# Pool queue of the expert phase: how semaphore waits are held ahead of the indirect gathers and the scatter-adds

A Trainium2 kernel in raw Bass, reviewed for correctness before it was run.

## The reference

~~~python
import jax, jax.numpy as jnp
from jax import lax
import numpy as np
D_MODEL = 1024
BATCH = 1
SEQ = 256
DEPTH = 1
DEC_BATCH = 1
DEC_SEQ = 1024
PAST_LEN = 128
H_RET = 4
DK_RET = 128
DV_RET = 128
RET_CHUNK = 128
H_HG = 4
DK_HG = 128
DV_HG = 128
HG_CHUNK = 64
N_EXPERTS = 16
CAPACITY_FACTOR = 2
D_EXPERT = 2048
ROPE_BASE = 10000.0
NORM_EPS = 1e-6
RET_QK = H_RET * DK_RET
RET_V = H_RET * DV_RET
HG_K = H_HG * DK_HG
HG_V = H_HG * DV_HG
COL_SIZES = [RET_QK, RET_QK, RET_V, RET_V, HG_K, HG_V, HG_K, HG_K, HG_V, D_MODEL, D_MODEL]
D_IN = int(sum(COL_SIZES))
kernel_name = "hybrid_bidir_retention_hgrn2_ec_moe"
def rms_norm(x, g):
    xf = x.astype(jnp.float32)
    y = xf * lax.rsqrt(jnp.mean(xf * xf, axis=-1, keepdims=True) + NORM_EPS)
    return (y * g.astype(jnp.float32)).astype(x.dtype)
def split_cols(u):
    offs = np.cumsum(COL_SIZES)[:-1].tolist()
    return jnp.split(u, offs, axis=-1)
def heads(t, n_heads):
    return t.reshape(t.shape[0], t.shape[1], n_heads, -1)
def flip_seq(t):
    return jnp.flip(t, axis=1)
def to_chunks(t, c):
    b, s, h, d = t.shape
    return t.reshape(b, s // c, c, h, d).transpose(0, 3, 1, 2, 4)
def from_chunks(t):
    b, h, n, c, d = t.shape
    return t.transpose(0, 2, 3, 1, 4).reshape(b, n * c, h, d)
def rotary(x):
    s, hd = x.shape[1], x.shape[-1]
    half = hd // 2
    inv = 1.0 / (ROPE_BASE ** (jnp.arange(half, dtype=jnp.float32) / half))
    ang = jnp.arange(s, dtype=jnp.float32)[:, None] * inv[None, :]
    cos = jnp.cos(ang)[None, :, None, :]
    sin = jnp.sin(ang)[None, :, None, :]
    x1, x2 = x[..., :half], x[..., half:]
    return jnp.concatenate([x1 * cos - x2 * sin, x1 * sin + x2 * cos], axis=-1)
def head_layer_norm(y, g):
    mu = jnp.mean(y, axis=-1, keepdims=True)
    yc = y - mu
    yn = yc * lax.rsqrt(jnp.mean(yc * yc, axis=-1, keepdims=True) + NORM_EPS)
    return yn.reshape(y.shape[0], y.shape[1], -1) * g.astype(jnp.float32)
def head_rms_norm(y, g):
    yn = y * lax.rsqrt(jnp.mean(y * y, axis=-1, keepdims=True) + NORM_EPS)
    return yn.reshape(y.shape[0], y.shape[1], -1) * g.astype(jnp.float32)
def retention_dir(q, k, v, log_gamma, strict):
    c = q.shape[3]
    pos = jnp.arange(c, dtype=jnp.float32)
    diff = pos[:, None] - pos[None, :]
    mask = (diff > 0) if strict else (diff >= 0)
    decay = jnp.where(mask[None], jnp.exp(log_gamma[:, None, None] * jnp.maximum(diff, 0.0)[None]), 0.0)
    scores = jnp.einsum('bhnid,bhnjd->bhnij', q, k) * decay[None, :, None]
    intra = jnp.einsum('bhnij,bhnjv->bhniv', scores, v)
    lg = log_gamma[:, None]
    k_dec = k * jnp.exp(lg * (c - 1 - pos))[None, :, None, :, None]
    t_chunk = jnp.einsum('bhnjd,bhnjv->nbhdv', k_dec, v)
    g_c = jnp.exp(log_gamma * c)[None, :, None, None]
    def step(r, t_n):
        return g_c * r + t_n, r
    _, r_prev = lax.scan(step, jnp.zeros_like(t_chunk[0]), t_chunk)
    q_dec = q * jnp.exp(lg * (pos + 1.0))[None, :, None, :, None]
    cross = jnp.einsum('bhnid,nbhdv->bhniv', q_dec, r_prev)
    return intra + cross
def retention_mixer(q, k, v, g, gn_w):
    qf = rotary(heads(q, H_RET).astype(jnp.float32))
    kf = rotary(heads(k, H_RET).astype(jnp.float32)) * (DK_RET ** -0.5)
    vf = heads(v, H_RET).astype(jnp.float32)
    log_gamma = jnp.log(1.0 - jnp.power(2.0, -5.0 - jnp.arange(H_RET, dtype=jnp.float32)))
    def run(qq, kk, vv, strict):
        return from_chunks(retention_dir(to_chunks(qq, RET_CHUNK), to_chunks(kk, RET_CHUNK),
                                         to_chunks(vv, RET_CHUNK), log_gamma, strict))
    y = run(qf, kf, vf, False) + flip_seq(run(flip_seq(qf), flip_seq(kf), flip_seq(vf), True))
    out = head_layer_norm(y, gn_w) * jax.nn.silu(g.astype(jnp.float32))
    return out.astype(q.dtype)
def gated_chunk_dir(q, k, v, logf):
    c = q.shape[3]
    causal = jnp.tril(jnp.ones((c, c), dtype=bool))
    def step(s, inp):
        qc, kc, vc, lfc = inp
        b = jnp.cumsum(lfc, axis=2)
        diff = b[:, :, :, None, :] - b[:, :, None, :, :]
        w = jnp.where(causal[:, :, None], jnp.exp(jnp.minimum(diff, 0.0)), 0.0)
        a = jnp.einsum('bhijd,bhjd->bhij', w * qc[:, :, :, None, :], kc)
        intra = jnp.einsum('bhij,bhjv->bhiv', a, vc)
        inter = jnp.einsum('bhid,bhdv->bhiv', qc * jnp.exp(b), s)
        b_last = b[:, :, -1:, :]
        s_new = jnp.exp(b_last[:, :, 0, :])[..., None] * s + jnp.einsum('bhjd,bhjv->bhdv', kc * jnp.exp(b_last - b), vc)
        return s_new, intra + inter
    mv = lambda t: jnp.moveaxis(t, 2, 0)
    bsz, h = q.shape[0], q.shape[1]
    s0 = jnp.zeros((bsz, h, q.shape[-1], v.shape[-1]), jnp.float32)
    _, o = lax.scan(step, s0, (mv(q), mv(k), mv(v), mv(logf)))
    return jnp.moveaxis(o, 0, 2)
def hgrn2_mixer(q, i, zf_fwd, zf_bwd, g, lb, gn_w):
    qf = heads(q, H_HG).astype(jnp.float32)
    inp = heads(i, H_HG).astype(jnp.float32)
    lbh = lb.reshape(H_HG, DK_HG)
    def log_forget(z):
        zf = heads(z, H_HG).astype(jnp.float32)
        return jnp.logaddexp(jnp.log(lbh), jnp.log1p(-lbh) + jax.nn.log_sigmoid(zf))
    def run(qq, ii, lf):
        kk = -jnp.expm1(lf)
        o = gated_chunk_dir(to_chunks(qq, HG_CHUNK), to_chunks(kk, HG_CHUNK),
                            to_chunks(ii, HG_CHUNK), to_chunks(lf, HG_CHUNK))
        return from_chunks(o)
    y = run(qf, inp, log_forget(zf_fwd)) + flip_seq(run(flip_seq(qf), flip_seq(inp), flip_seq(log_forget(zf_bwd))))
    out = head_rms_norm(y, gn_w) * jax.nn.silu(g.astype(jnp.float32))
    return out.astype(q.dtype)
def expert_choice_ffn(h, w_router, w_gate, w_up, w_down):
    bsz, s, d = h.shape
    t = h.reshape(bsz * s, d)
    n_tok = bsz * s
    cap = CAPACITY_FACTOR * n_tok // N_EXPERTS
    aff = jax.nn.softmax((t @ w_router).astype(jnp.float32), axis=-1)
    gate, idx = lax.top_k(aff.T, cap)
    xe = t[idx]
    a = jnp.einsum('ecd,edf->ecf', xe, w_gate)
    u = jnp.einsum('ecd,edf->ecf', xe, w_up)
    ye = jnp.einsum('ecf,efd->ecd', jax.nn.silu(a) * u, w_down)
    ye = ye * gate[..., None].astype(ye.dtype)
    out = jnp.zeros_like(t).at[idx.reshape(-1)].add(ye.reshape(-1, d))
    return out.reshape(bsz, s, d)
def encoder_layer(x, c, w_ada, b_ada, g_pre1, g_post1, w_in, gn_ret, gn_hg, lb, w_br_ret, w_br_hg,
                  w_out, g_pre2, g_post2, w_router, w_gate, w_up, w_down):
    mod = jax.nn.silu(c) @ w_ada + b_ada
    sh1, sc1, ga1, sh2, sc2, ga2 = jnp.split(mod[:, None, :], 6, axis=-1)
    h = rms_norm(x, g_pre1) * (1.0 + sc1) + sh1
    u = h @ w_in
    qr, kr, vr, gr, qh, ih, ffh, fbh, gh, za, zb = split_cols(u)
    y_ret = retention_mixer(qr, kr, vr, gr, gn_ret)
    y_hg = hgrn2_mixer(qh, ih, ffh, fbh, gh, lb, gn_hg)
    merged = jax.nn.sigmoid(za) * (y_ret @ w_br_ret) + jax.nn.sigmoid(zb) * (y_hg @ w_br_hg)
    x = x + ga1 * rms_norm(merged @ w_out, g_post1)
    h2 = rms_norm(x, g_pre2) * (1.0 + sc2) + sh2
    x = x + ga2 * rms_norm(expert_choice_ffn(h2, w_router, w_gate, w_up, w_down), g_post2)
    return x
def setup_inputs(seed: int = 0) -> dict:
    key = jax.random.key(seed)
    ks = jax.random.split(key, 24)
    nrm = lambda k, shape, scale: jax.random.normal(k, shape, jnp.float32) * scale
    gain = lambda k, shape: 1.0 + 0.01 * jax.random.normal(k, shape, jnp.float32)
    L, D = DEPTH, D_MODEL
    return {
        "x_prompt": nrm(ks[0], (BATCH, SEQ, D), 1.0),
        "x_sample": nrm(ks[1], (DEC_BATCH, DEC_SEQ, D), 1.0),
        "c_prompt": nrm(ks[2], (BATCH, D), 1.0),
        "c_sample": nrm(ks[3], (DEC_BATCH, D), 1.0),
        "w_ada": nrm(ks[4], (L, D, 6 * D), 0.5 * D ** -0.5),
        "b_ada": nrm(ks[5], (L, 6 * D), 0.01),
        "g_pre1": gain(ks[6], (L, D)),
        "g_post1": gain(ks[7], (L, D)),
        "w_in": nrm(ks[8], (L, D, D_IN), D ** -0.5),
        "gn_ret": gain(ks[9], (L, RET_V)),
        "gn_hg": gain(ks[10], (L, HG_V)),
        "lb_logits": nrm(ks[11], (L + 1, HG_K), 0.5),
        "w_br_ret": nrm(ks[12], (L, RET_V, D), RET_V ** -0.5),
        "w_br_hg": nrm(ks[13], (L, HG_V, D), HG_V ** -0.5),
        "w_out": nrm(ks[14], (L, D, D), D ** -0.5),
        "g_pre2": gain(ks[15], (L, D)),
        "g_post2": gain(ks[16], (L, D)),
        "w_router": nrm(ks[17], (L, D, N_EXPERTS), D ** -0.5),
        "w_gate": nrm(ks[18], (L, N_EXPERTS, D, D_EXPERT), D ** -0.5),
        "w_up": nrm(ks[19], (L, N_EXPERTS, D, D_EXPERT), D ** -0.5),
        "w_down": nrm(ks[20], (L, N_EXPERTS, D_EXPERT, D), D_EXPERT ** -0.5),
    }
def reference(x_prompt, x_sample, c_prompt, c_sample, w_ada, b_ada, g_pre1, g_post1, w_in, gn_ret, gn_hg,
              lb_logits, w_br_ret, w_br_hg, w_out, g_pre2, g_post2, w_router, w_gate, w_up, w_down):
    lower_bounds = jnp.cumsum(jax.nn.softmax(lb_logits.astype(jnp.float32), axis=0), axis=0)
    xp, xs = x_prompt, x_sample
    for l in range(DEPTH):
        params = (w_ada[l], b_ada[l], g_pre1[l], g_post1[l], w_in[l], gn_ret[l], gn_hg[l], lower_bounds[l],
                  w_br_ret[l], w_br_hg[l], w_out[l], g_pre2[l], g_post2[l], w_router[l], w_gate[l], w_up[l], w_down[l])
        xp = encoder_layer(xp, c_prompt, *params)
        xs = encoder_layer(xs, c_sample, *params)
    return (xp, xs)
_drawn_inputs = setup_inputs
def setup_inputs(seed=0):
    import zlib
    import numpy as np
    out = dict(_drawn_inputs(seed))
    spreads = {}
    factors = {'g_pre1': 2.843,
     'g_post1': 3.163,
     'gn_ret': 6.272,
     'gn_hg': 5.029,
     'g_pre2': 2.682,
     'g_post2': 8.0}
    for name, (base, spread) in spreads.items():
        noise = np.random.default_rng([zlib.crc32(name.encode()), seed]).standard_normal(out[name].shape)
        drawn = base * np.exp(spread * noise) if base else spread * noise
        out[name] = __import__('jax').numpy.asarray(drawn.astype(out[name].dtype))
    for name, factor in factors.items():
        out[name] = (out[name] * factor).astype(out[name].dtype)
    return out
~~~

## The kernel before

This version passed the check below.

Parts that the change does not touch are left out, as marked.

~~~python
from contextlib import ExitStack
import numpy as np
import concourse.bass as bass
from concourse import mybir
F32 = mybir.dt.float32
U32 = mybir.dt.uint32
U8 = mybir.dt.uint8
ALU = mybir.AluOpType
ACT = mybir.ActivationFunctionType
AX_X = mybir.AxisListType.X
P = 128
D = 1024
KC = D // P
SEQS = (256, 1024)
NTOK = sum(SEQS)
NT = NTOK // P
TILE_GROUP = [0 if t < SEQS[0] // P else 1 for t in range(NT)]
FIRST_TILE = [TILE_GROUP.index(g) for g in range(2)]
LAST_TILE = [NT - 1 - TILE_GROUP[::-1].index(g) for g in range(2)]
HEADS = 4
NCOLG = 9
QR, KR, VR, GR, QH, IH, FF, FB, GH = range(NCOLG)
LEVELS = (64, 32, 16, 8, 4)
EPS = 1e-6
LOG_FORGET_MIN = -20.0
NE = 16
DE = 2048
CAPS = tuple(2 * s // NE for s in SEQS)
CAPT = sum(CAPS)
BLKS = [(0, 512), (512, 512), (1024, 256)]
TGRP = [(0, 4), (4, 4), (8, 2)]
# ... lines 32 to 65 left out
def phase_modulation(nc, t):
    with ExitStack() as ctx:
        sb = lambda n, s, d=F32: ctx.enter_context(nc.sbuf_tensor(n, s, d))
        sem = lambda n: ctx.enter_context(nc.semaphore(n))
# ... lines 70 to 75 left out
        NW = 2
# ... lines 77 to 87 left out
        ps_mod = [ctx.enter_context(nc.psum_tensor(f"ps_mod{i}", [P, 512], F32)) for i in range(2)]
        ps_col = ctx.enter_context(nc.psum_tensor("ps_col", [P, 512], F32))
        ps_x = [ctx.enter_context(nc.psum_tensor(f"ps_x{i}", [P, 512], F32)) for i in range(4)]
# ... lines 91 to 94 left out
        s_xt, s_xact, s_xdve = sem("m_xt"), sem("m_xact"), sem("m_xdve")
        s_rows, s_gate, s_gsb, s_lb = sem("m_rows"), sem("m_gate"), sem("m_gsb"), sem("m_lb")
        s_gstore = sem("m_gstore")
        NSMALL = 13
        NJ = 6 * D // 512
        EARLY = 4
        w_ada = t.w_ada[0].rearrange("(p k) n -> p k n", k=KC)
        def evacuate(eng, u):
# ... lines 103 to 105 left out
            for c in range(4):
# ... lines 107 to 111 left out
                else:
                    ins = eng.tensor_scalar(dst, src, a, b, ALU.mult, ALU.add)
            ins.then_inc(s_xact if u % 2 == 0 else s_xdve, 1)
        block = ctx.enter_context(nc.Block())
# ... lines 116 to 144 left out
        def _(pe):
# ... lines 146 to 177 left out
            columns([(2, 3), (3, 4)])
            pe.wait_ge(s_rows, 2)
            for n in range(8):
                v, g, hf = n // 4, n // 2 % 2, n % 2
# ... lines 182 to 210 left out
        def _(dve):
            dve.wait_ge(s_small, 16 * NSMALL)
            dve.tensor_sub(lb_diff[:], lb_cols[:, 0], lb_cols[:, 1]).then_inc(s_lb, 1)
            dve.wait_ge(s_ss, NT)
            dve.tensor_scalar(rstd[:], ssum[:], 1.0 / D, EPS, ALU.mult, ALU.add)
            dve.drain()
            dve.reciprocal(rstd[:], rstd[:]).then_inc(s_var, 1)
# ... lines 218 to 225 left out
            dve.tensor_copy(t.head_cols[:, :, 0], lb_low[:])
            dve.tensor_scalar(t.head_cols[:, :, 1], lb_low[:], -1.0, 1.0, ALU.mult, ALU.add)
            dve.tensor_copy(t.head_cols[:, :, 2], gn_cols[:, 0])
            dve.tensor_copy(t.head_cols[:, :, 3], gn_cols[:, 1])
            def rows(j):
                dve.wait_ge(s_mod, j + 1)
                dve.tensor_tensor(mod[:, j * 512:(j + 1) * 512], ps_mod[j % 2][0:2, :],
                                  mod[:, j * 512:(j + 1) * 512], ALU.add).then_inc(s_modsb, 1)
            def scale_shift(n, scale, shift, v):
                dve.wait_ge(s_col, n + 1)
# ... lines 236 to 238 left out
                dve.scalar_tensor_tensor(out=scale, in0=sc, scalar=1.0,
                                         in1=pre_cols[:, n].unsqueeze(2).to_broadcast([P, KC, 2]),
                                         op0=ALU.add, op1=ALU.mult)
                dve.drain()
                dve.sem_inc(s_cols, 1)
# ... lines 244 to 251 left out
            for n, v in enumerate((2, 5)):
                dve.tensor_tensor(gate_rows[:, n], mod[:, v * D:(v + 1) * D], post[:, n], ALU.mult).then_inc(s_rows, 1)
            for n in range(8):
                v, g, hf = n // 4, n // 2 % 2, n % 2
                dve.wait_ge(s_gate, n + 1)
                dve.tensor_copy(gates[:, v, g, hf * 512:(hf + 1) * 512], ps_mod[n % 2][:]).then_inc(s_gsb, 1)
def phase_heads(nc, t):
    with ExitStack() as ctx:
        sb = lambda n, s, d=F32: ctx.enter_context(nc.sbuf_tensor(n, s, d))
        psum = lambda n: ctx.enter_context(nc.psum_tensor(n, [P, 512], F32))
        names = []
        def sem(n):
            names.append(ctx.enter_context(nc.semaphore("h_" + n)))
# ... lines 265 to 327 left out
        NHG = len(units)
# ... lines 329 to 334 left out
        NI = len(items)
        def s_units_before(i):
            return 3 * max(0, i - 4)
        SU_HSTATE = 3 * (NI - 4)
        SU_RSCORE = SU_HSTATE + 4
        SU_RSTATE = SU_RSCORE + 3
# ... lines 341 to 380 left out
        with nc.Fori(0, HEADS) as n:
            with nc.Block() as block:
# ... lines 383 to 603 left out
                def _(pool):
# ... lines 605 to 610 left out
                    for tl in range(NT):
# ... lines 612 to 617 left out
                        pool.tensor_tensor(o[:, :, 0], mc[:, :, 0], ms[:, :, 1], ALU.subtract)
                        pool.tensor_tensor(o[:, :, 1], ms[:, :, 0], mc[:, :, 1], ALU.add).then_inc(s_rot, 1)
                @block.vector
                def _(dve):
# ... lines 622 to 630 left out
                    for d in range(2):
                        dve.wait_ge(s_lnc, d + 1)
                        dve.wait_ge(s_ln, 2)
                        for tl in range(NT):
                            row = logf[:, d, tl, 1:129]
                            dve.tensor_tensor_scan(row, ones[:], row, 0.0, ALU.mult, ALU.add)
                    dve.drain()
                    def gate(u, m0, b):
# ... lines 639 to 698 left out
                    def mask(i):
# ... lines 700 to 707 left out
                        for g in range(3):
# ... lines 709 to 713 left out
                            if kind == "leaf":
# ... lines 715 to 717 left out
                                else:
                                    tv = tmp[:, 0:m * P].rearrange("p (t x) -> p t x", x=P)
                                    dve.tensor_tensor(tv, src, msk, ALU.mult).then_inc(s_sfree, 1)
                                    dve.drain()
                                    dve.tensor_tensor(dst, dst, tv, ALU.add)
                                    dve.drain()
                            else:
# ... lines 725 to 758 left out
                    def chain(su0, st, decay):
                        for k in range(4):
# ... lines 761 to 764 left out
                            for x, tl in enumerate(part):
# ... lines 766 to 769 left out
                                else:
                                    dve.scalar_tensor_tensor(out=st[:, d, to], in0=st[:, d, tl], scalar=decay(d, tl),
                                                             in1=src, op0=ALU.mult, op1=ALU.add)
                                dve.drain()
                            dve.sem_inc(s_sfree, 1)
# ... lines 775 to 801 left out
                    dve.drain()
                    dve.tensor_tensor(rstd[:, 0], rstd[:, 0], mv[:, 0, :, 1], ALU.add)
                    dve.tensor_copy(rstd[:, 1], mv[:, 1, :, 1])
                    dve.drain()
                    dve.tensor_scalar(rstd[:], rstd[:], EPS, None, ALU.add)
                    dve.drain()
                    dve.reciprocal(rstd[:], rstd[:]).then_inc(s_rec, 1)
# ... lines 809 to 834 left out
def phase_merge(nc, t):
    with ExitStack() as ctx:
        sb = lambda n, s, d=F32: ctx.enter_context(nc.sbuf_tensor(n, s, d))
        sem = lambda n: ctx.enter_context(nc.semaphore("g_" + n))
# ... lines 839 to 843 left out
        ps = [[ctx.enter_context(nc.psum_tensor(f"ps_g{i}{k}", [P, 512], F32)) for k in range(4)] for i in range(2)]
        s_y, s_mm, s_sig, s_free, s_part, s_add = (sem(n) for n in ("y", "mm", "sig", "free", "part", "add"))
        s_w = [sem(f"w{i}") for i in range(2)]
        ZA = NCOLG * HEADS * P
        w_zv = t.w_in[0][:, ZA:ZA + 2 * D].rearrange("(c p) (z o x) -> z o p c x", p=P, z=2, o=KC)
        w_bv = [w[0].rearrange("(h p) (o x) -> o p h x", p=P, o=KC) for w in (t.w_br_ret, t.w_br_hg)]
        UN = 6
# ... lines 851 to 909 left out
        def _(pool):
            pool.sem_inc(s_add, 2)
            with pool.Fori(0, KC // 2) as i:
                for u in range(UN):
                    o, m = BLKS[u % 3]
                    pool.wait_ge(s_part, i * UN + (u + 1))
                    pool.tensor_tensor(t.mergedT[:, i * 2 + u // 3, o:o + m], part[:, u % 2, 0, 0:m],
                                       part[:, u % 2, 1, 0:m], ALU.add).then_inc(s_add, 1)
def phase_residual(nc, t):
    with ExitStack() as ctx:
        sb = lambda n, s, d=F32: ctx.enter_context(nc.sbuf_tensor(n, s, d))
        sem = lambda n: ctx.enter_context(nc.semaphore("r_" + n))
        psum = lambda n: ctx.enter_context(nc.psum_tensor(n, [P, 512], F32))
# ... lines 923 to 979 left out
        def _(pool):
            pool.memset(zero[:], 0.0).then_inc(s["zero"], 1)
            for tl in range(NT):
                pool.wait_ge(s["scaled"], tl + 1)
                pool.wait_ge(s_x[tl % 3], 16 * (tl // 3 + 1))
                pool.tensor_tensor(x1[:, tl % 3], x1[:, tl % 3], x[:, tl % 3], ALU.add).then_inc(s["x1"], 1)
        @block.tensor
        def _(pe):
# ... lines 988 to 1022 left out
            for tl in range(NT):
                mm = pe.transpose(ps_l[0][:, tl * NE:(tl + 1) * NE], lgT[:, tl * P:(tl + 1) * P], t.ident[0:NE, 0:NE])
            mm.then_inc(s["lt"], 1)
            pe.wait_ge(s["aff"], 1)
            for g, (o, m) in enumerate(TGRP):
                bank = [ps_o[0][0], ps_o[0][1], ps_o[1][0]][g]
                for k in range(m):
                    mm = pe.transpose(bank[0:NE, k * P:(k + 1) * P], lg[:, o + k], t.ident[:])
                mm.then_inc(s["at"], 1)
        @block.scalar
        def _(act):
            def squares(tl):
                act.wait_ge(s["o"], tl + 1)
                for hf in range(2):
                    ins = act.activation(junk[:, hf * 512:(hf + 1) * 512], ps_o[tl % 2][hf][:], ACT.Square,
                                         accum_out=ss[:, 0, tl, hf:hf + 1])
                ins.then_inc(s["ss"], 1)
                act.wait_ge(s["var"], tl + 1)
                act.activation(std[:, 0, tl:tl + 1], var[:, 0, tl:tl + 1], ACT.Sqrt).then_inc(s["std"], 1)
            def norm(tl):
                act.wait_ge(s["x1"], tl + 1)
                act.drain()
                act.activation(junk[:], x1[:, tl % 3], ACT.Square, accum_out=ss[:, 1, tl, 0:1]).then_inc(s["ss2"], 1)
                act.wait_ge(s["var2"], tl + 1)
                act.activation(std[:, 1, tl:tl + 1], var[:, 1, tl:tl + 1], ACT.Sqrt)
                act.drain()
                if tl >= 2:
                    act.wait_ge(s_nd[tl % 2], 16 * (tl // 2))
                    act.wait_ge(s["t"], 2 * (tl - 1))
                act.activation(normed[:, tl % 2], x1[:, tl % 3], ACT.Identity, scale=std[:, 1, tl:tl + 1]).then_inc(s["n"], 1)
            def modulate(tl):
                act.wait_ge(s["t"], 2 * tl + 1)
                g = TILE_GROUP[tl]
                if tl >= 2:
                    act.wait_ge(s["l"], tl - 1)
                for c in range(4):
                    ins = act.activation(h2T[:, tl % 2, c], ps_t[0][:, c * P:(c + 1) * P], ACT.Identity,
                                         scale=t.scale2[:, c, g:g + 1], bias=t.shift2[:, c, g:g + 1])
                ins.then_inc(s["ta"], 1)
            for k in range(NT + 2):
                if k < NT:
                    act.drain()
                    squares(k)
                if 1 <= k < NT + 1:
                    norm(k - 1)
                if k >= 2:
                    modulate(k - 2)
            act.wait_ge(s["sm"], 1)
            act.activation(lg[:], lg[:], ACT.Exp).then_inc(s["exp"], 1)
        @block.vector
        def _(dve):
            def variance(k, tl):
                v = var[:, k, tl:tl + 1]
                dve.wait_ge(s["ss" if k == 0 else "ss2"], tl + 1)
                if k == 0:
                    dve.tensor_tensor(v, ss[:, 0, tl, 0:1], ss[:, 0, tl, 1:2], ALU.add)
                    dve.drain()
                dve.tensor_scalar(v, v if k == 0 else ss[:, 1, tl, 0:1], 1.0 / D, EPS, ALU.mult, ALU.add)
                dve.drain()
                dve.reciprocal(v, v).then_inc(s["var" if k == 0 else "var2"], 1)
            def scaled(tl):
                g = TILE_GROUP[tl]
                dve.wait_ge(s["std"], tl + 1)
                if tl >= 3:
                    dve.wait_ge(s_x1d[tl % 3], 16 * (tl // 3))
                    dve.wait_ge(s["n"], tl - 2)
                for hf in range(2):
                    sl = slice(hf * 512, (hf + 1) * 512)
                    ins = dve.scalar_tensor_tensor(out=x1[:, tl % 3, sl], in0=ps_o[tl % 2][hf][:],
                                                   scalar=std[:, 0, tl:tl + 1], in1=gate[:, g, sl],
                                                   op0=ALU.mult, op1=ALU.mult)
                dve.drain()
                dve.sem_inc(s["scaled"], 1)
            def modulate(tl):
                dve.wait_ge(s["t"], 2 * tl + 2)
                g = TILE_GROUP[tl]
                if tl >= 2:
                    dve.wait_ge(s["l"], tl - 1)
                for c in range(4):
                    ins = dve.tensor_scalar(h2T[:, tl % 2, 4 + c], ps_t[1][:, c * P:(c + 1) * P],
                                            t.scale2[:, 4 + c, g:g + 1], t.shift2[:, 4 + c, g:g + 1], ALU.mult, ALU.add)
                ins.then_inc(s["tv"], 1)
            def logits(tl):
                dve.wait_ge(s["l"], tl + 1)
                dve.tensor_copy(lgT[:, tl * P:(tl + 1) * P], ps_l[tl % 2][0:NE, 0:P]).then_inc(s["lc"], 1)
            dve.wait_ge(s["g"], 32)
            for k in range(NT + 3):
                if k < NT:
                    variance(0, k)
                    scaled(k)
                if 1 <= k < NT + 1:
                    variance(1, k - 1)
                if 2 <= k < NT + 2:
                    modulate(k - 2)
                if k >= 3:
                    logits(k - 3)
            dve.wait_ge(s["lt"], 1)
            lp = ps_l[0][:, 0:NT * NE].rearrange("p (t e) -> p t e", e=NE)
            dve.tensor_reduce(mx[:], lp, AX_X, ALU.max)
            dve.drain()
            dve.tensor_tensor(lg[:], lp, mx[:].unsqueeze(2).to_broadcast([P, NT, NE]), ALU.subtract).then_inc(s["sm"], 1)
            dve.wait_ge(s["exp"], 1)
            dve.tensor_reduce(mx[:], lg[:], AX_X, ALU.add)
            dve.drain()
            dve.reciprocal(mx[:], mx[:])
            dve.drain()
            dve.tensor_tensor(lg[:], lg[:], mx[:].unsqueeze(2).to_broadcast([P, NT, NE]), ALU.mult).then_inc(s["aff"], 1)
            for g, (o, m) in enumerate(BLKS):
                bank = [ps_o[0][0], ps_o[0][1], ps_o[1][0]][g]
                dve.wait_ge(s["at"], g + 1)
                dve.tensor_copy(affT[:, o:o + m], bank[0:NE, 0:m]).then_inc(s["done"], 1)
def expert_load(eng, t, ring, slot, e, j, sem):
    eng.dma_start(ring[:, slot, 0:8].rearrange("p k f -> p k f"), t.w_gate_v[e][:, j]).then_inc(sem, 16)
    eng.dma_start(ring[:, slot, 8:16], t.w_up_v[e][:, j]).then_inc(sem, 16)
    eng.dma_start(ring[:, slot, 16:24].rearrange("p (c k) f -> p c (k f)", c=2), t.w_down_v[e][:, j]).then_inc(sem, 16)
def phase_choice(nc, t):
    with ExitStack() as ctx:
        sb = lambda n, s, d=F32: ctx.enter_context(nc.sbuf_tensor(n, s, d))
        sem = lambda n: ctx.enter_context(nc.semaphore("c_" + n))
        best = sb("best", [NE, CAPT])
        found = sb("found", [NE, CAPT], U32)
        foundf = sb("foundf", [NE, CAPT])
        affT = sb("affT_c", [NE, NTOK])
        s_a = sem("a")
        ps = ctx.enter_context(nc.psum_tensor("ps_c", [P, 512], F32))
        s_f, s_t = sem("f"), sem("t")
        CS = CAPS[1]
        block = ctx.enter_context(nc.Block())
        @block.sync
        def _(sp):
            sp.dma_start(affT[:], t.aff_dram).then_inc(s_a, 16)
            for j in range(4):
                expert_load(sp, t, t.ring, j, 0, j, t.s_ring[j])
        @block.vector
        def _(dve):
            dve.wait_ge(s_a, 16)
            for g, o in ((0, CS), (1, 0)):
                aff = affT[:, 0:SEQS[0]] if g == 0 else affT[:, SEQS[0]:NTOK]
                for k in range(o, o + CAPS[g], 8):
                    v = best[:, k:k + 8]
                    dve.max(out=v, in_=aff)
                    dve.drain()
                    dve.max_index(out=found[:, k:k + 8], in_max=v, in_values=aff)
                    dve.match_replace(out=aff, in_to_replace=v, in_values=aff, imm_value=-1.0)
                    dve.drain()
            dve.tensor_copy(foundf[:, CS:CAPT], found[:, CS:CAPT])
            dve.tensor_scalar(foundf[:, 0:CS], found[:, 0:CS], float(SEQS[0]), None, ALU.add)
            dve.drain()
            dve.sem_inc(s_f, 1)
            dve.wait_ge(s_t, 1)
            dve.tensor_copy(t.gate_s[:, 0:NE], ps[:, 0:NE])
            dve.tensor_copy(t.idx_s[:, 0:NE], ps[:, NE:2 * NE])
            dve.tensor_copy(t.gate_p[:, 0:NE], ps[0:CAPS[0], 2 * NE:3 * NE])
            dve.tensor_copy(t.idx_p[:, 0:NE], ps[0:CAPS[0], 3 * NE:4 * NE])
            dve.tensor_copy(t.idx_s[:, NE:NE + 1], ps[:, NE:NE + 1])
            dve.tensor_copy(t.idx_p[:, NE:NE + 1], ps[0:CAPS[0], 3 * NE:3 * NE + 1])
        @block.tensor
        def _(pe):
            pe.wait_ge(s_f, 1)
            i16 = t.ident[0:NE, 0:NE]
            pe.transpose(ps[:, 0:NE], best[:, 0:CS], i16)
            pe.transpose(ps[:, NE:2 * NE], foundf[:, 0:CS], i16)
            pe.transpose(ps[0:CAPS[0], 2 * NE:3 * NE], best[:, CS:CAPT], i16)
            pe.transpose(ps[0:CAPS[0], 3 * NE:4 * NE], foundf[:, CS:CAPT], i16).then_inc(s_t, 1)
def phase_experts(nc, t):
    CS, CP = CAPS[1], CAPS[0]
    NJ = DE // 256
    NQ = 2 * NJ
    with ExitStack() as ctx:
        sb = lambda n, s, d=F32: ctx.enter_context(nc.sbuf_tensor(n, s, d))
        sem = lambda n: ctx.enter_context(nc.semaphore("e_" + n))
        psum = lambda n: ctx.enter_context(nc.psum_tensor(n, [P, 512], F32))
        rows_s = sb("rows_s", [CS, D])
        rows_p = sb("rows_p", [CP, D])
        xT = sb("xT", [P, KC, CAPT])
        silu = sb("silu", [P, 2, CAPT])
        hid = sb("hid", [P, 2, CAPT])
        yT = sb("yT_e", [P, KC, CAPT])
        out_s = sb("out_s", [CS, D])
        out_p = sb("out_p", [CP, D])
        gate_s = sb("gate_now_s", [CS, 1])
        gate_p = sb("gate_now_p", [CP, 1])
        next_s, next_p = sb("next_s", [CS, 1], U32), sb("next_p", [CP, 1], U32)
        now_s, now_p = sb("now_s", [CS, 1], U32), sb("now_p", [CP, 1], U32)
        ps_gu = [psum(f"ps_gu{i}") for i in range(2)]
        ps_y = [psum(f"ps_ye{i}") for i in range(3)]
        ps_t = [psum(f"ps_te{i}") for i in range(3)]
        s_rows = sem("rows")
        s_gu = sem("gu")
        s_silu = sem("silu")
        s_hid = sem("hid")
        s_down = sem("down")
        s_xt = sem("xt")
        s_xact, s_xdve = sem("xact"), sem("xdve")
        s_yact, s_ydve = sem("yact"), sem("ydve")
        s_yt = sem("yt")
        s_oact, s_odve = sem("oact"), sem("odve")
        s_gate = sem("gate")
        s_add = sem("add")
        s_ix = sem("ix")
        def chunks(bank):
            return range(3 * bank, min(3 * bank + 3, KC))
        block = ctx.enter_context(nc.Block())
        @block.sync
        def _(sp):
            with sp.Fori(0, NE - 1) as e:
                for j in range(NJ):
                    sp.wait_ge(s_down, e * NQ + 2 * (j + 1))
                    expert_load(sp, t, t.ring, j % 4, e if j < 4 else e + 1, (j + 4) % NJ, t.s_ring[j % 4])
            for j in range(4):
                sp.wait_ge(s_down, (NE - 1) * NQ + 2 * (j + 1))
                expert_load(sp, t, t.ring, j, NE - 1, j + 4, t.s_ring[j])
        @block.gpsimd
        def _(pool):
            def gather():
                pool.wait_ge(s_rows, 32)
                pool.drain()
                fetch()
            def fetch():
                pool.indirect_dma_start(out=rows_s[:], out_offset=None, in_=t.xn_dram,
                                        in_offset=bass.IndirectOffsetOnAxis(ap=next_s[:, 0:1], axis=0)).then_inc(s_rows, 16)
                pool.indirect_dma_start(out=rows_p[:], out_offset=None, in_=t.xn_dram,
                                        in_offset=bass.IndirectOffsetOnAxis(ap=next_p[:, 0:1], axis=0)).then_inc(s_rows, 16)
            pool.tensor_copy(next_s[:], t.idx_s[:, 0:1])
            pool.tensor_copy(next_p[:], t.idx_p[:, 0:1])
            pool.drain()
            fetch()
            with pool.Fori(0, NE) as e:
                pool.wait_ge(s_rows, e * 32 + 32)
                pool.tensor_copy(next_s[:], t.idx_s[:, bass.ds(e + 1, 1)])
                pool.tensor_copy(next_p[:], t.idx_p[:, bass.ds(e + 1, 1)])
                pool.wait_ge(s_xt, e * 3 + 3)
                gather()
                pool.wait_ge(s_add, e * 32)
                pool.tensor_copy(now_s[:], t.idx_s[:, bass.ds(e, 1)])
                pool.tensor_copy(now_p[:], t.idx_p[:, bass.ds(e, 1)])
                pool.drain()
                pool.wait_ge(s_oact, e * 2 + 2)
                pool.wait_ge(s_odve, e * 2 + 2)
                pool.wait_ge(s_rows, 32)
                pool.indirect_dma_start(out=t.moe_dram, out_offset=bass.IndirectOffsetOnAxis(ap=now_s[:, 0:1], axis=0),
                                        in_=out_s[:], in_offset=None, compute_op=ALU.add).then_inc(s_add, 16)
                pool.indirect_dma_start(out=t.moe_dram, out_offset=bass.IndirectOffsetOnAxis(ap=now_p[:, 0:1], axis=0),
                                        in_=out_p[:], in_offset=None, compute_op=ALU.add).then_inc(s_add, 16)
            pool.wait_ge(s_add, 32 * NE)
        @block.tensor
        def _(pe):
            def turn_rows(bank):
                for k, c in enumerate(chunks(bank)):
                    o = k * CAPT
                    pe.transpose(ps_t[bank][:, o:o + CS], rows_s[:, c * P:(c + 1) * P], t.ident[:])
                    mm = pe.transpose(ps_t[bank][:, o + CS:o + CAPT], rows_p[:, c * P:(c + 1) * P], t.ident[0:CP, 0:CP])
                mm.then_inc(s_xt, 1)
            def gate_up(q, e):
                j, f = divmod(q, 2)
                w = t.ring[:, j % 4]
                if f == 0:
                    pe.wait_ge(t.s_ring[j % 4], e * 96 + 48 * (j // 4 + 1))
                pe.wait_ge(s_hid, e * NQ + (q + 1))
                for m in range(2):
                    for c in range(KC):
                        mm = pe.matmul(ps_gu[q % 2][:, m * CAPT:(m + 1) * CAPT], w[:, 8 * m + c, f * P:(f + 1) * P],
                                       xT[:, c], start=(c == 0), stop=(c == KC - 1))
                mm.then_inc(s_gu, 1)
            def down(q, e):
                j, f = divmod(q, 2)
                w = t.ring[:, j % 4, 16 + 4 * f:20 + 4 * f].rearrange("p k f -> p (k f)")
                pe.wait_ge(s_hid, e * NQ + (q + 3))
                for c in range(KC):
                    o = c % 3 * CAPT
                    mm = pe.matmul(ps_y[c // 3][:, o:o + CAPT], w[:, c * P:(c + 1) * P], hid[:, q % 2],
                                   start=(q == 0 and c % 3 == 0), stop=(q == NQ - 1), skip_group_check=True)
                mm.then_inc(s_down, 1)
            pe.wait_ge(s_rows, 32)
            for bank in range(3):
                turn_rows(bank)
            with pe.Fori(0, NE) as e:
                pe.wait_ge(s_xact, e * 2 + 2)
                pe.wait_ge(s_xdve, e + 1)
                for q in range(NQ):
                    gate_up(q, e)
                    if q >= 1:
                        down(q - 1, e)
                pe.wait_ge(s_rows, e * 32 + 64)
                pe.wait_ge(s_oact, e * 2)
                pe.wait_ge(s_odve, e * 2)
                for bank in range(3):
                    turn_rows(bank)
                down(NQ - 1, e)
                pe.wait_ge(s_yact, e + 1)
                pe.wait_ge(s_ydve, e + 1)
                for k in range(4):
                    bank = ps_t[k % 3]
                    if k == 0:
                        pe.wait_ge(s_xact, e * 2 + 4)
                        pe.wait_ge(s_xdve, e + 2)
                    if k == 3:
                        pe.wait_ge(s_oact, e * 2 + 1)
                    n, o = (CS, 0) if k < 2 else (CP, CS)
                    for c in range(4):
                        mm = pe.transpose(bank[0:n, c * P:(c + 1) * P], yT[:, 4 * (k % 2) + c, o:o + n], t.ident[:])
                    mm.then_inc(s_yt, 1)
        def rows_to_xT(eng, bank, act):
            for k, c in enumerate(chunks(bank)):
                for g, (o, n) in ((1, (0, CS)), (0, (CS, CP))):
                    dst, src = xT[:, c, o:o + n], ps_t[bank][:, k * CAPT + o:k * CAPT + o + n]
                    a, b = t.scale2[:, c, g:g + 1], t.shift2[:, c, g:g + 1]
                    ins = eng.activation(dst, src, ACT.Identity, scale=a, bias=b) if act else \
                        eng.tensor_scalar(dst, src, a, b, ALU.mult, ALU.add)
            return ins
        @block.scalar
        def _(act):
            act.wait_ge(s_xt, 1)
            rows_to_xT(act, 0, True).then_inc(s_xact, 1)
            act.wait_ge(s_xt, 3)
            rows_to_xT(act, 2, True).then_inc(s_xact, 1)
            with act.Fori(0, NE) as e:
                for q in range(NQ):
                    act.wait_ge(s_gu, e * NQ + (q + 1))
                    act.activation(silu[:, q % 2], ps_gu[q % 2][:, 0:CAPT], ACT.Silu).then_inc(s_silu, 1)
                for bank in (0, 2):
                    act.wait_ge(s_xt, e * 3 + (4 + bank))
                    rows_to_xT(act, bank, True).then_inc(s_xact, 1)
                act.wait_ge(s_down, e * NQ + NQ)
                act.activation(yT[:, 3:6], ps_y[1][:, 0:3 * CAPT].rearrange("p (c n) -> p c n", c=3),
                               ACT.Copy).then_inc(s_yact, 1)
                act.wait_ge(s_gate, e + 1)
                act.wait_ge(s_add, e * 32)
                act.wait_ge(s_yt, e * 4 + 1)
                act.activation(out_s[:, 0:512], ps_t[0][:], ACT.Identity, scale=gate_s[:, 0:1]).then_inc(s_oact, 1)
                act.wait_ge(s_yt, e * 4 + 3)
                act.activation(out_p[:, 0:512], ps_t[2][0:CP, :], ACT.Identity, scale=gate_p[:, 0:1]).then_inc(s_oact, 1)
        @block.vector
        def _(dve):
            dve.sem_inc(s_hid, 2)
            dve.wait_ge(s_xt, 2)
            rows_to_xT(dve, 1, False).then_inc(s_xdve, 1)
            with dve.Fori(0, NE) as e:
                for q in range(NQ):
                    dve.wait_ge(s_silu, e * NQ + (q + 1))
                    dve.tensor_tensor(hid[:, q % 2], silu[:, q % 2], ps_gu[q % 2][:, CAPT:2 * CAPT],
                                      ALU.mult).then_inc(s_hid, 1)
                dve.wait_ge(s_xt, e * 3 + 5)
                rows_to_xT(dve, 1, False).then_inc(s_xdve, 1)
                dve.wait_ge(s_oact, e * 2)
                dve.tensor_copy(gate_s[:], t.gate_s[:, bass.ds(e, 1)])
                dve.tensor_copy(gate_p[:], t.gate_p[:, bass.ds(e, 1)])
                dve.drain()
                dve.sem_inc(s_gate, 1)
                dve.wait_ge(s_down, e * NQ + NQ)
                dve.tensor_copy(yT[:, 0:3], ps_y[0][:, 0:3 * CAPT].rearrange("p (c n) -> p c n", c=3))
                dve.tensor_copy(yT[:, 6:8], ps_y[2][:, 0:2 * CAPT].rearrange("p (c n) -> p c n", c=2))
                dve.drain()
                dve.sem_inc(s_ydve, 1)
                dve.wait_ge(s_add, e * 32)
                dve.wait_ge(s_yt, e * 4 + 2)
                dve.tensor_scalar(out_s[:, 512:D], ps_t[1][:], gate_s[:, 0:1], None, ALU.mult).then_inc(s_odve, 1)
                dve.wait_ge(s_yt, e * 4 + 4)
                dve.tensor_scalar(out_p[:, 512:D], ps_t[0][0:CP, :], gate_p[:, 0:1], None, ALU.mult).then_inc(s_odve, 1)
def phase_output(nc, t):
    with ExitStack() as ctx:
        sb = lambda n, s, d=F32: ctx.enter_context(nc.sbuf_tensor(n, s, d))
        sem = lambda n: ctx.enter_context(nc.semaphore("o_" + n))
        moe = sb("moe", [P, NT, D])
        x1 = sb("x1_o", [P, NT, D])
        gate = sb("gate2", [P, 2, D])
        junk = sb("junk_o", [P, D])
        ss = sb("ss_o", [P, NT])
        s_g, s_ss, s_var, s_std, s_y, s_x1, s_st = (sem(n) for n in ("g", "ss", "var", "std", "y", "x1", "st"))
        HALF = 5
        s_m = [sem(f"m{i}") for i in range(NT // HALF)]
        outs = [t.y_prompt[0], t.y_sample[0]]
        block = ctx.enter_context(nc.Block())
        @block.sync
        def _(sp):
            for k in range(NT // HALF):
                sl = slice(k * HALF, (k + 1) * HALF)
                sp.dma_start(moe[:, sl], t.moe_dram.rearrange("(t p) d -> p t d", p=P)[:, sl]).then_inc(s_m[k], 16)
            sp.dma_start(gate[:], t.gates_dram[:, 1]).then_inc(s_g, 16)
            sp.dma_start(x1[:], t.x1_dram.rearrange("(t p) d -> p t d", p=P)).then_inc(s_x1, 16)
            for tl in range(NT):
                g = TILE_GROUP[tl]
                o = (tl - FIRST_TILE[g]) * P
                sp.wait_ge(s_y, tl + 1)
                sp.dma_start(outs[g][o:o + P], x1[:, tl]).then_inc(s_st, 16)
            sp.wait_ge(s_st, 16 * NT)
        @block.scalar
        def _(act):
            for tl in range(NT):
                act.wait_ge(s_m[tl // HALF], 16)
                act.drain()
                act.activation(junk[:], moe[:, tl], ACT.Square, accum_out=ss[:, tl:tl + 1])
            act.drain()
            act.sem_inc(s_ss, 1)
            act.wait_ge(s_var, 1)
            act.activation(ss[:], ss[:], ACT.Sqrt).then_inc(s_std, 1)
        @block.vector
        def _(dve):
            dve.wait_ge(s_ss, 1)
            dve.tensor_scalar(ss[:], ss[:], 1.0 / D, EPS, ALU.mult, ALU.add)
            dve.drain()
            dve.reciprocal(ss[:], ss[:]).then_inc(s_var, 1)
            dve.wait_ge(s_std, 1)
            dve.wait_ge(s_g, 16)
            for tl in range(NT):
                dve.scalar_tensor_tensor(out=moe[:, tl], in0=moe[:, tl], scalar=ss[:, tl:tl + 1],
                                         in1=gate[:, TILE_GROUP[tl]], op0=ALU.mult, op1=ALU.mult).then_inc(t.s_moe, 1)
        @block.gpsimd
        def _(pool):
            pool.wait_ge(s_x1, 16)
            for tl in range(NT):
                pool.wait_ge(t.s_moe, tl + 1)
                pool.tensor_tensor(x1[:, tl], x1[:, tl], moe[:, tl], ALU.add).then_inc(s_y, 1)
class Tensors:
    pass
def build_program(nc, ins, outs, stop=99):
    t = Tensors()
    t.__dict__.update(ins)
    t.__dict__.update(outs)
    scratch = lambda n, s: nc.dram_tensor(n, s, F32).ap()
# ... lines 1443 to 1450 left out
    with ExitStack() as ctx:
        sb = lambda n, s, d=F32: ctx.enter_context(nc.sbuf_tensor(n, s, d))
# ... lines 1453 to 1456 left out
        with ExitStack() as mix:
            t.hT = mix.enter_context(nc.sbuf_tensor("hT", [P, KC, NTOK], F32))
            phase_modulation(nc, t)
            phase_heads(nc, t)
            t.mergedT = mix.enter_context(nc.sbuf_tensor("mergedT", [P, KC, NTOK], F32))
# ... lines 1462 to 1468 left out
        t.s_ring = [ctx.enter_context(nc.semaphore(f"ring{i}")) for i in range(4)]
# ... lines 1470 to 1475 left out
    with ExitStack() as ctx:
        t.s_moe = ctx.enter_context(nc.semaphore("o_moe"))
        phase_output(nc, t)
_INS = ["x_prompt", "x_sample", "c_prompt", "c_sample", "w_ada", "b_ada", "g_pre1", "g_post1", "w_in", "gn_ret",
        "gn_hg", "lb_logits", "w_br_ret", "w_br_hg", "w_out", "g_pre2", "g_post2", "w_router", "w_gate", "w_up", "w_down"]
def kernel(**inputs):
# ... lines 1482 to 1485 left out
    for prefix, group in (("in_", {n: inputs[n] for n in _INS}), ("const_", shape_constants())):
        for name, a in group.items():
# ... lines 1488 to 1490 left out
            ins[key] = nc.dram_tensor(prefix + name, a.shape, mybir.dt.from_np(a.dtype), kind="ExternalInput").ap()
    for name, s in (("y_prompt", SEQS[0]), ("y_sample", SEQS[1])):
        outs[name] = nc.dram_tensor("out_" + name, (1, s, D), F32, kind="ExternalOutput").ap()
# ... lines 1494 to 1497 left out
~~~

## The change

The expert loop's Pool queue gathers token rows and scatter-adds expert outputs through indirect DMAs, each placed behind waits whose thresholds depend on the loop register. Previously an always-satisfied constant wait on `s_rows` stood between those register waits and the drain or DMA that followed. The change puts a tiny Pool add on a two-element tile there, so that an ordinary compute instruction carries the register waits. The tile is zeroed once before the loop; the add reads column 0 and writes column 1, so it never depends on its own result.

~~~diff
--- before.py
+++ after.py
@@ -1199,8 +1199,9 @@
         hid = sb("hid", [P, 2, CAPT])
         yT = sb("yT_e", [P, KC, CAPT])
         out_s = sb("out_s", [CS, D])
         out_p = sb("out_p", [CP, D])
+        tick = sb("tick", [1, 2])
         gate_s = sb("gate_now_s", [CS, 1])
         gate_p = sb("gate_now_p", [CP, 1])
         next_s, next_p = sb("next_s", [CS, 1], U32), sb("next_p", [CP, 1], U32)
         now_s, now_p = sb("now_s", [CS, 1], U32), sb("now_p", [CP, 1], U32)
@@ -1233,17 +1234,20 @@
                 sp.wait_ge(s_down, (NE - 1) * NQ + 2 * (j + 1))
                 expert_load(sp, t, t.ring, j, NE - 1, j + 4, t.s_ring[j])
         @block.gpsimd
         def _(pool):
+            def take_waits():
+                pool.tensor_tensor(tick[:, 1:2], tick[:, 0:1], tick[:, 0:1], ALU.add)
             def gather():
-                pool.wait_ge(s_rows, 32)
+                take_waits()
                 pool.drain()
                 fetch()
             def fetch():
                 pool.indirect_dma_start(out=rows_s[:], out_offset=None, in_=t.xn_dram,
                                         in_offset=bass.IndirectOffsetOnAxis(ap=next_s[:, 0:1], axis=0)).then_inc(s_rows, 16)
                 pool.indirect_dma_start(out=rows_p[:], out_offset=None, in_=t.xn_dram,
                                         in_offset=bass.IndirectOffsetOnAxis(ap=next_p[:, 0:1], axis=0)).then_inc(s_rows, 16)
+            pool.memset(tick[:], 0.0)
             pool.tensor_copy(next_s[:], t.idx_s[:, 0:1])
             pool.tensor_copy(next_p[:], t.idx_p[:, 0:1])
             pool.drain()
             fetch()
@@ -1258,9 +1262,9 @@
                 pool.tensor_copy(now_p[:], t.idx_p[:, bass.ds(e, 1)])
                 pool.drain()
                 pool.wait_ge(s_oact, e * 2 + 2)
                 pool.wait_ge(s_odve, e * 2 + 2)
-                pool.wait_ge(s_rows, 32)
+                take_waits()
                 pool.indirect_dma_start(out=t.moe_dram, out_offset=bass.IndirectOffsetOnAxis(ap=now_s[:, 0:1], axis=0),
                                         in_=out_s[:], in_offset=None, compute_op=ALU.add).then_inc(s_add, 16)
                 pool.indirect_dma_start(out=t.moe_dram, out_offset=bass.IndirectOffsetOnAxis(ap=now_p[:, 0:1], axis=0),
                                         in_=out_p[:], in_offset=None, compute_op=ALU.add).then_inc(s_add, 16)
~~~

## The check

The check is the build for the chip, then a run in the instruction-level simulator with its race detector on. The run must end, and the outputs must be finite and agree with the reference within bounds. The ways it can end:

A. it passes
B. a data race: two accesses to the same memory (SBUF, PSUM or DRAM) that nothing orders, a PSUM bank conflict among them
C. a semaphore race: a wait that different increments can meet, or an increment or clear that is not ordered with a wait and can change what the wait sees
D. deadlock or hang: instructions wait on each other for ever, whether the build finds the cycle, the simulator stops, or the run times out
E. NaN or inf turns up in an output or on the way
F. wrong values: finite, but they differ from the reference by more than the check allows
G. a read of memory that was never written or still holds another tile's data, or an access out of bounds
H. the build refuses the kernel: no space, an operand or instruction that the hardware rules do not allow, or a check of the builder such as low-precision accumulation
I. the chip stops the program with an error

## The review, before the run

**What was removed.** Both `pool.wait_ge(s_rows, 32)` lines were already satisfied. Each trip opens with `pool.wait_ge(s_rows, e * 32 + 32)`, which is at least 32, and nothing visible clears `s_rows`. Removing them loses no ordering.

**Gather, `rows_s`/`rows_p` overwritten while PE may still read.** `pool.wait_ge(s_xt, e * 3 + 3)` now precedes the add, followed by `pool.drain()` and `fetch()`. PE gives 3 increments in its prologue and 3 per trip, so 3e+3 means the previous rows were fully turned. The drain keeps the DMA behind the add. It also covers `next_s` and `next_p`, copied just before. Safe.

**Scatter, `out_s`/`out_p` read by DMA.** ACT and DVE each add 2 per trip, and both waits ask for `e * 2 + 2`. The DMA follows the add with no drain. It does not read `tick`; it only needs the waits to have passed in Pool program order. These DMAs are generated by Pool itself, behind the add in one queue. `now_s` and `now_p` were drained earlier in the trip. Safe if Pool's program order carries the waits, which is likely.

**Counts.**
- `s_rows` is 32 before the loop plus 32 per trip. Pool asks for 32e+32 and PE for 32e+64 after trip e's gather. Both are met.
- `s_add` is 32 per trip. The final wait is 32·16 = 512, and 16 trips supply 512.

**Deadlock.** The gather's add needs `s_xt` 3e+3, from PE's prologue or trip e−1. The scatter's add needs trip e's outputs. Those need trip e's gather, which was issued earlier, and `s_add` 32e from the previous trip. There is no cycle.

**`tick` initialisation.** `pool.memset(tick[:], 0.0)` writes both columns, and the prologue's `pool.drain()` stands before the first add. Column 0 is never written again, so no add reads a fresh result. 0 + 0 stays finite and feeds nothing.

**`tick` write after write, the least trusted place.** Both calls write `tick[:, 1:2]`.
- Within a trip, two drains separate them.
- Across the back edge, the scatter's add in trip e and the gather's add in trip e+1 are separated only by two DMAs, two `tensor_copy` calls and waits. No drain stands there.
- The waits do not help. `s_xt` 3e+6 and `s_rows` 32e+64 both come from work that precedes the scatter's add. The `s_add` wait comes after the gather's add.
- If the detector counts undrained writes by one engine as unordered, it reports this on the second trip. The `act.drain()` before each `junk` write in `phase_output` hints that the author has guarded such pairs.

Against a report: both adds touch partition 0, which the Trainium skill's "GPSIMD Engine Reference" assigns to a single core that takes its shares one after another. The skill's VectorE page names read-after-write as the same-engine hazard. `phase_choice`, which passed, lets `match_replace` overwrite `aff` right after `max_index` reads it, with no drain. So the detector does not demand a drain for every same-engine pair. That pair is write-after-read, so the point is not fully closed.

**Build rules.** An fp32 add on Pool with SBUF operands and a register wait before it already exists in `phase_merge`. Both inputs start on the same partition. Three register waits ahead of one instruction already occur on ACT in this phase. `tick` needs 8 bytes per partition, beside a ring of 4·24·256·4 = 96 KiB and roughly 30 KiB of phase tiles. Later tiles stay 4-byte aligned.

**Reused SBUF.** `tick` may sit where an earlier phase had its tiles. It is written at the same point as `next_s`, so the same block boundary protects it.

**Numerics.** The data path is unchanged.

Chances: A 58%, B 31%, C 2%, D 3%, E 0%, F 1%, G 1%, H 3%, I 1%.

Forecast: A.

## The result

The version failed with a data race.

~~~text
RaceCondition: Single-core race (core 0)
WRITE(tick) without proper synchronization with prior op WRITE(tick) which is Pool instruction #154, but this WRITE is only synchronized with Pool instructions through #153.
Prior Instruction I-4141 :  PL TensorTensor wait:S[e_odve]>=R[Pool_tmp_4137] out=[dt.float32@tick_set+1:[[2, 1], [1, 1]]] in=[dt.float32@tick_set:[[2, 1], [1, 1]], dt.float32@tick_set:[[2, 1], [1, 1]]] op=AluOpType.add 
Current Instruction I-4117 :  PL TensorTensor wait:S[e_xt]>=R[Pool_tmp_4114] out=[dt.float32@tick_set+1:[[2, 1], [1, 1]]] in=[dt.float32@tick_set:[[2, 1], [1, 1]], dt.float32@tick_set:[[2, 1], [1, 1]]] op=AluOpType.add 
~~~

## The repair

A later version passed the same check. Against the failing version:

~~~diff
--- before.py
+++ after.py
@@ -1231,21 +1231,21 @@
                     sp.wait_ge(s_down, e * NQ + 2 * (j + 1))
                     expert_load(sp, t, t.ring, j % 4, e if j < 4 else e + 1, (j + 4) % NJ, t.s_ring[j % 4])
             for j in range(4):
                 sp.wait_ge(s_down, (NE - 1) * NQ + 2 * (j + 1))
                 expert_load(sp, t, t.ring, j, NE - 1, j + 4, t.s_ring[j])
         @block.gpsimd
         def _(pool):
             def take_waits():
                 pool.tensor_tensor(tick[:, 1:2], tick[:, 0:1], tick[:, 0:1], ALU.add)
+                pool.drain()
             def gather():
                 take_waits()
-                pool.drain()
                 fetch()
             def fetch():
                 pool.indirect_dma_start(out=rows_s[:], out_offset=None, in_=t.xn_dram,
                                         in_offset=bass.IndirectOffsetOnAxis(ap=next_s[:, 0:1], axis=0)).then_inc(s_rows, 16)
                 pool.indirect_dma_start(out=rows_p[:], out_offset=None, in_=t.xn_dram,
                                         in_offset=bass.IndirectOffsetOnAxis(ap=next_p[:, 0:1], axis=0)).then_inc(s_rows, 16)
             pool.memset(tick[:], 0.0)
             pool.tensor_copy(next_s[:], t.idx_s[:, 0:1])
             pool.tensor_copy(next_p[:], t.idx_p[:, 0:1])
~~~

## Why

**The lines at fault.** `take_waits()` always writes the same element: `pool.tensor_tensor(tick[:, 1:2], tick[:, 0:1], tick[:, 0:1], ALU.add)`. It is called twice per trip. In `gather()` the call is followed by `pool.drain()`. Before the scatter it is followed directly by two `pool.indirect_dma_start` calls, with no drain.

**Which pair the tool names.** The waits printed with each add identify it. The prior write carries `wait:S[e_odve]`, so it is the add behind `pool.wait_ge(s_odve, e * 2 + 2)`, in front of the scatter. The current write carries `wait:S[e_xt]`, so it is the add in `gather()`.

I-4117 stands before I-4141 in code order, yet I-4141 ran first. The pair therefore spans the loop's back edge: the scatter's add of some trip e, then the gather's add of trip e+1. A later trip cannot be the partner, because the drain in trip e+1's `gather()` would lie between. The message does not give e.

**What stands between the two writes.** In Pool order there are:
- the two scatter DMAs;
- `pool.wait_ge(s_rows, e * 32 + 32)`, which in trip e+1 asks for 32e+64;
- the two copies into `next_s` and `next_p`;
- `pool.wait_ge(s_xt, e * 3 + 3)`, which asks for 3e+6.

The 64 on top of 32e comes from gathers issued before the scatter's add. The 3e+6 comes from PE transposes of those gathered rows. Neither shows that the add has finished, and the add itself increments nothing. `pool.wait_ge(s_add, e * 32)` comes after the gather's add.

The last point that orders Pool against itself is the drain after the `now_p` copy, just before the scatter's add. That fits the message: the add is #154 and the ordering reaches only #153. No printed listing maps #153 to that drain, so this step is inferred.

**The other `tick` pairs are ordered.** The prologue's `pool.drain()` separates the memset from the first add. Within a trip, the drain in `gather()` and the drain after the `now_p` copy separate the two adds.

**The repair.** `pool.drain()` moves from `gather()` into `take_waits()`. The gather path keeps the same sequence of add, drain, `fetch()`, so the line removed from `gather()` only makes room for the move. The effective change is one new drain after the scatter's add. A drain waits for the engine to go idle, so the add has finished before anything later on Pool, the next trip's add included.

This gives the pair a real order rather than hiding it, although the values it protects are never used. The repaired version passes with the constant waits on `s_rows` still removed and the memset and tile unchanged. Those edits alone therefore do not cause the report.

**What is not settled.** The repaired drain also holds the scatter DMAs until the add has finished. No run shows whether they needed that. Giving each call its own output column should also remove this report, because each column's successive writes would then have a drain between them (not run).

## On a chip

No harm is to be expected from this pair of writes; only the checker objects to it. Whether the scatter DMAs need the added drain on a chip is not shown. Both adds write 0.0 + 0.0 to a column that nothing reads, and by the Trainium skill's "GPSIMD Engine Reference" one Q7 core owns partition 0 and starts the next instruction after its share of the previous one. This rests on the code and that page; no chip run is shown.

## The review in hindsight

The review named the exact pair, the back edge, the missing drain and the waits that do not help, then chose A with B at 31%.

The sentence "So the detector does not demand a drain for every same-engine pair." holds; the step that went wrong was to count it against a report on this pair. It rested on `max_index` reading `aff` before `match_replace` writes it, which is write-after-read, as the review itself noted. The pair at hand is write-after-write, and the review showed no passing example of one without ordering. It also used a chip argument, one core serving partition 0 in turn, to predict a checker that asks for recorded ordering.

The passing code pointed the other way. In `phase_output`, `act.drain()` stands in front of every write of `junk`, a buffer that is only rewritten. `next_s` and `now_s` are rewritten each trip with a drain between their writes. `hid` and `silu` are reused only after a semaphore chain through other engines. The scatter's add broke this pattern with neither a drain nor an increment. The review cited the `junk` drains and then gave them less weight than the `aff` pair.

## What to carry to other kernels

When an instruction with a dummy output is added to a loop, treat that output as a real buffer and pair its last write in one trip with its first write in the next. In this check a same-engine write-after-write on Pool, with no drain or semaphore order between the two writes, was reported even though both writes stored the same unread value. A passing write-after-read without a drain is no evidence that write-after-write is accepted.
